# A change to a kernel

A Trainium2 kernel in raw Bass. Each change is traced through the code before it is run; then its result is given, and at the end why.

## The inputs

From the reference program:

~~~python
D_MODEL = 1024
BATCH = 1
SEQ = 256
DEPTH = 1
HEAD_DIM = 64
N_HEADS_FOX = 8
N_HEADS_MOBA = 8
FOX_WIDTH = N_HEADS_FOX * HEAD_DIM
MOBA_WIDTH = N_HEADS_MOBA * HEAD_DIM
MIX_WIDTH = FOX_WIDTH + MOBA_WIDTH
IN_WIDTH = 3 * FOX_WIDTH + 3 * MOBA_WIDTH + N_HEADS_FOX
Q_BLOCK = 128
MOBA_BLOCK = 256
MOBA_TOPK = 3
MOBA_Q_CHUNK = 64
NUM_BUCKETS = 32
MAX_DISTANCE = 128
N_EXPERTS = 32
TOP_K = 4
D_EXPERT = D_MODEL
SWIGLU_LIMIT = 7.0
SWIGLU_ALPHA = 1.702
EXPERT_ROW_BLOCK = 128
RMS_EPS = 1e-6
D_FF = 2816
F_GROUPS = 4
F_GROUP_CH = 128
F_WIDTH = F_GROUPS * F_GROUP_CH
DA_HEADS = 4
DA_HEAD_DIM = 64
DA_V_DIM = 2 * DA_HEAD_DIM
QK_WIDTH = DA_HEADS * 2 * DA_HEAD_DIM
V_WIDTH = DA_HEADS * DA_V_DIM
GATE_WIDTH = 2 * D_MODEL
IN_WIDTH_2 = F_WIDTH + 2 * QK_WIDTH + V_WIDTH + GATE_WIDTH
REL_BUCKETS = 32
REL_MAX_DIST = 128
NORM_EPS = 1e-6
SUBLN_EPS = 1e-5
_drawn_inputs = setup_inputs
def setup_inputs(seed=0):
    out = dict(first_inputs(seed))
    for name, value in second_inputs(seed + 1).items():
        if name != "x":
            out[name + "_2"] = value
    return out
def setup_inputs(seed=0):
    import zlib
    import numpy as np
    out = dict(_drawn_inputs(seed))
    spreads = {}
    factors = {'g_post_ffn': 3.39,
     'b_router': 2.841,
     'b_gate_up': 8.0,
     'b_down': 8.0,
     'ffn1_norm_2': 6.884,
     'mix_norm_2': 4.402,
     'lambda_q2_2': 37.52,
     'lambda_k2_2': 200.0,
     'subln_g_2': 179.325,
     'ffn2_norm_2': 29.562,
     'final_norm_2': 22.516,
     'rel_bias_2': 7.101,
     'lambda_k1_2': 4.118}
    for name, (base, spread) in spreads.items():
        noise = np.random.default_rng([zlib.crc32(name.encode()), seed]).standard_normal(out[name].shape)
        drawn = base * np.exp(spread * noise) if base else spread * noise
        out[name] = jnp.asarray(drawn.astype(out[name].dtype))
    for name, factor in factors.items():
        out[name] = (out[name] * factor).astype(out[name].dtype)
    return out
~~~

## The kernel

This version passes the check below. Parts that the changes do not touch are left out, as marked.

~~~python
import math
from contextlib import ExitStack
import concourse.bass as bass
import numpy as np
from concourse import mybir
F32 = mybir.dt.float32
F32R = mybir.dt.float32r
I32 = mybir.dt.int32
U32 = mybir.dt.uint32
ALU = mybir.AluOpType
ACT = mybir.ActivationFunctionType
AX = mybir.AxisListType.X
P = 128
T = 256
TT = T // P
D = 1024
KT = D // P
HALF = 512
DH = 64
# ... lines 20 to 60 left out
def two_blocks(nc, a, const1, const2, out):
    with ExitStack() as ctx:
# ... lines 63 to 69 left out
        def sem(name):
            if name not in sems:
                sems[name] = ctx.enter_context(nc.semaphore(name))
            return sems[name]
        PS = ctx.enter_context(nc.psum_tensor("PS", [P, 8, HALF], F32))
        ring = sb("ring", SLOTS * SLAB)
        ring_at = last_address(SLOTS * SLAB)
        X = sb("X", TT * D)[:, :].rearrange("p (t d) -> p t d", t=TT)
# ... lines 78 to 85 left out
        K1 = sb("ident", P)
# ... lines 87 to 89 left out
        VC = sb("veccols", 104)
        AB = sb("adacols", 32)
        ST = sb("stats", 96)
# ... lines 93 to 95 left out
        def area(off, *shape, parts=P):
            n = int(np.prod(shape))
            assert off + n <= ARENA_COLS
            v = arena[0:parts, off:off + n]
            if len(shape) == 2:
                v = v.rearrange("p (a b) -> p a b", a=shape[0])
            elif len(shape) == 3:
                v = v.rearrange("p (a b c) -> p a b c", a=shape[0], b=shape[1])
            return v
        ident = K1[:, :]
        ones = ONES[:, :]
        BIAS2 = area(0, 4, TT, T)
        GGF = area(2048, D)
        GGM = area(3072, D)
        SCORE_BANK = (0, 1, 5)
# ... lines 111 to 126 left out
        RB1 = area(4352, 8, parts=NE)
        VROWS = area(4480, P, parts=R_END)
        BK = area(12752, TT, T)
        FEX = area(10240, 3, 16)
        MIXT = XNf[:, :].rearrange("p (k t) -> p k t", k=KT)
        YS = area(3072, NGR, D)
        GA = [area(5120 + QC * c, QC) for c in range(NCH)]
        HIDT = [area(5120 + QC * c, 2, P) for c in range(NCH)]
        BGU = area(7168, 2 * D)
        XTE = [HTf[:, 1024 * g:1024 * (g + 1)].rearrange("p (k j) -> p k j", k=KT) for g in range(NGR)]
        SEL = [area(9216 + 256 * g, TT, GR) for g in range(NGR)]
        GC, SIG, UC = (area(9728 + QC * j, QC) for j in range(3))
        SG = [area(10496 + 256 * g, TT, GR) for g in range(NGR)]
        SGT = [area(11008 + 256 * g, T) for g in range(NGR)]
        POS = area(11520, NGR, TT, 33)
        GT = area(11652, TT, 33)
        BKM = area(11776, TT * T)
        ESEL = [area(12288 + CH * j, CH) for j in range(2)]
        WR = area(5120, KT, NE)
        BRR = area(5376, NE, parts=1)
        BDN = area(4096, D, parts=NE)
        GTT = area(5440, T, parts=NE)
        LG = area(5696, TT, NE)
        MK = area(5760, TT, NE)
        RT = area(5824, TT, 64)
        IXU = area(5952, TT, 8).bitcast(U32)
        NP = T + TT
        POS_RAW, POS_HI, POS_LO = (arena[:, 260 * j:260 * j + NP].bitcast(I32) for j in range(3))
        POS_HF, POS_LF = (arena[:, 780 + 260 * j:780 + 260 * j + NP] for j in range(2))
        REL = area(1300, TT, T)
        RTMP = area(0, TT, T)
        GS = area(4096, KT, T)
        HH = part("hidden_high", arena_at, 6144, FT * T)[:, :].rearrange("p (k t) -> p k t", k=FT)
        HL = part("hidden_low", ring_at, SLAB, FT * T)[:, :].rearrange("p (k t) -> p k t", k=FT)
        HTH = part("ht_high", ht_at, 0, KT * T)[:, :].rearrange("p (k t) -> p k t", k=KT)
        HTL = part("ht_low", arena_at, 2048, KT * T)[:, :].rearrange("p (k t) -> p k t", k=KT)
        WHf = part("weights_high", ring_at, 0, 4 * D)
        WLf = part("weights_low", ring_at, 4 * D, 4 * D)
        FNR = area(0, D)
        SGB = area(4096, KT, 2, T)
        QT2, KT2, V2 = area(8192, 4, T), area(9216, 4, T), area(10240, TT, HALF)
        CS = area(11264, TT, 2 * T)
        CC = area(12288, 2, P)
# ... lines 170 to 176 stand in the diff
        MT = HT
        LAMR = area(12800, 4, DH, parts=1)
        MG = area(3072, HALF)
        ADA, WIN, WOUT, MOE0 = [0, 1, 5, 6, 7, 8], [2, 3, 4], 9, 10
        FF1 = MOE0 + 3 * NE
        WIN2, WFA, WOUT2, FF2 = FF1 + 9, FF1 + 13, FF1 + 15, FF1 + 16
        N_SLABS = FF2 + 9
        stream = [*range(WIN2 + 2), WOUT2, *range(WIN2 + 2, WOUT2), *range(FF2, N_SLABS)]
        slot_of, full_count, slab_before, uses, last_in = {}, {}, {}, [0] * SLOTS, [None] * SLOTS
        turn = 0
        for g in stream:
            if g < FF1:
                slot = g % SLOTS
            elif g == WOUT2:
                slot = 1
            else:
                slot = 2 + turn % 2
                turn += 1
            uses[slot] += 1
            slot_of[g], full_count[g], slab_before[g] = slot, 16 * uses[slot], last_in[slot]
            last_in[slot] = g
        def slab_view(g):
            s = slot_of[g]
            return ring[:, s * SLAB:(s + 1) * SLAB].rearrange("p (k n) -> p k n", k=KT)
        def rows(w, k0, nk, n0, n):
            return w[k0 * P:(k0 + nk) * P, n0:n0 + n].rearrange("(k p) n -> p k n", p=P)
        sources = {}
        for part, g in enumerate(ADA):
            sources[g] = rows(a["w_ada"][0], 0, KT, part * D, D)
        for j, g in enumerate(WIN):
            sources[g] = rows(a["w_in"][0], 0, KT, j * D, D)
        sources[WOUT] = rows(a["w_out"][0], 0, KT, 0, D)
        for base, n in ((FF1, "ffn1"), (FF2, "ffn2")):
            for j in range(3):
                w = min(D, DFF - j * D)
                sources[base + 2 * j] = rows(a[n + "_wg_2"][0], 0, KT, j * D, w)
                sources[base + 2 * j + 1] = rows(a[n + "_wu_2"][0], 0, KT, j * D, w)
                sources[base + 6 + j] = rows(a[n + "_wd_2"][0], j * KT, w // P, 0, D)
        for j in range(4):
            sources[WIN2 + j] = rows(a["w_in_2"][0], 0, KT, j * D, D)
        sources[WFA] = rows(a["w_fourier_out_2"][0], 0, 4, 0, D)
        sources[WFA + 1] = rows(a["w_attn_out_2"][0], 0, 4, 0, D)
        sources[WOUT2] = rows(a["w_out_2"][0], 0, KT, 0, D)
# ... lines 220 to 277 left out
        q_units(WIN2, HALF, QT2, "scale")
        q_units(WIN2 + 1, 0, KT2, "copy")
# ... lines 280 to 302 left out
        def before(e, c=0):
# ... lines 304 to 402 left out
        def _(pool):
# ... lines 404 to 432 left out
            def link(ins):
                step[0] += 1
                ins.then_inc(sem("pool_step"), 1)
                pool.wait_ge(sem("pool_step"), step[0])
# ... lines 437 to 450 left out
            pool.memset(BIAS2, 0.0).then_inc(sem("buckets_ready"), 1)
# ... lines 452 to 455 left out
        def _(act):
# ... lines 457 to 460 left out
            def f(out_, in_, func=ACT.Copy, **kw):
                return nc.scalar.activation(out_, in_, func, **kw)
# ... lines 463 to 473 left out
            def copy_units(u0, u1):
                for u in units[u0:u1]:
# ... lines 476 to 486 left out
                    if u["op"] == "scale":
                        ins = nc.scalar.mul(u["dst"], src, DH ** -0.5)
# ... lines 489 to 491 left out
            def norm(k, scale, bias):
                for tt in range(TT):
# ... lines 494 to 497 left out
                    f(XN[:, tt, :], X[:, tt, :], ACT.Square, accum_out=ST[:, tt:tt + 1]).then_inc(sem("norm_ssq"), 1)
                    act.wait_ge(sem("norm_ms"), TT * k + tt + 1)
                    f(ST[:, 4 + tt:5 + tt], ST[:, 2 + tt:3 + tt], ACT.Sqrt).then_inc(sem("norm_root"), 1)
                if scale is None:
                    return
                if k >= 2:
                    if k != 3:
                        split_until(split[0] + 1)
                    for kt in range(KT):
                        act.wait_ge(sem("norm_turned"), KT // 2 * k + kt // 2 + 1)
                        f(HTH[:, kt, :], PS[:, kt // 2, (kt % 2) * T:(kt % 2 + 1) * T],
                          scale=scale[:, kt:kt + 1]).then_inc(sem("ht_high"), 1)
                    return
                for n, kt in enumerate((2, 3, 6, 7)):
                    act.wait_ge(sem("norm_turned"), KT // 2 * k + kt // 2 + 1)
                    src = PS[:, kt // 2, (kt % 2) * T:(kt % 2 + 1) * T]
                    if n == 0 and bias is not None:
                        act.wait_ge(sem("ada_cols"), 2 * (k + 1))
                    if bias is None:
                        ins = f(HT[:, kt, :], src, scale=scale[:, kt:kt + 1])
                    else:
                        ins = f(HT[:, kt, :], src, ACT.Identity, scale=scale[:, kt:kt + 1], bias=bias[:, kt:kt + 1])
                    ins.then_inc(sem("ht_A"), 1)
            def post_norm(k):
                for b in range(4):
                    f(XNf[:, b * HALF:(b + 1) * HALF], PS[:, 4 + b, :], ACT.Square,
                      accum_out=ST[:, 8 + b:9 + b]).then_inc(sem("post_ssq"), 1)
                for tt in range(TT):
                    act.wait_ge(sem("post_ms"), TT * k + tt + 1)
                    f(ST[:, 14 + tt:15 + tt], ST[:, 12 + tt:13 + tt], ACT.Sqrt).then_inc(sem("post_root"), 1)
# ... lines 528 to 532 left out
            f(FEX[:, 2, :], FEX[:, 0, :], ACT.Exp, scale=-1.0).then_inc(sem("forget_exp"), 1)
            act.wait_ge(sem("forget_one"), 1)
            f(FEX[:, 0, :], FEX[:, 2, :], ACT.Ln).then_inc(sem("forget_ln"), 1)
            for t in range(NHEAD + 2):
                if t < NHEAD:
# ... lines 538 to 542 left out
                    b, bank = t % 3, SCORE_BANK[t % 3]
                    f(PR[b][:, 0:P], PS[:, bank, 0:P], ACT.Exp, bias=ST[:, 16 + 2 * b:17 + 2 * b],
                      accum_out=ST[:, 22 + 2 * b:23 + 2 * b])
                    f(PR[b][:, P:3 * P], PS[:, bank, P:3 * P], ACT.Exp, bias=ST[:, 17 + 2 * b:18 + 2 * b],
                      accum_out=ST[:, 23 + 2 * b:24 + 2 * b]).then_inc(sem("att_exp"), 1)
# ... lines 548 to 556 left out
            for tt in range(TT):
                act.wait_ge(sem("router_max"), tt + 1)
                f(RT[:, tt, 16:20], RT[:, tt, 0:4], ACT.Exp, bias=RT[:, tt, 24:25],
                  accum_out=RT[:, tt, 25:26]).then_inc(sem("router_exp"), 1)
# ... lines 561 to 567 left out
                def body(g):
                    act.wait_ge(sem("xt_mm"), g_done(e, g))
                    f(XTE[g], PS[:, 0:2, :].rearrange("p b (k j) -> p (b k) j", k=KT // 2)).then_inc(sem("xt_sb"), 1)
                return body
            n0 = act.value_load(CNT[0:1, 0:1], min_val=0, max_val=T)
            groups(act, n0, 0, gathered(0), [sem("xt_sb")])
            with act.Fori(0, NE // 4) as i:
                for q in range(4):
                    e = i * 4 + q
                    n = load_count(act, e) if q == 0 else nn
                    def gate(c):
                        act.wait_ge(sem("gate_min"), done(e, c))
                        act.wait_ge(sem("gated"), before(e, c))
                        f(SIG, GC, ACT.Sigmoid, scale=1.702).then_inc(sem("sig"), 1)
                    chunks(act, n, e, gate, [sem("sig")])
                    nn = load_count(act, e + 1)
                    act.wait_ge(sem("up_mm"), done(e))
                    groups(act, nn, e + 1, gathered(e + 1), [sem("xt_sb")])
                    act.wait_ge(sem("combined"), g_before(e))
                    def selections(g):
                        act.wait_ge(sem("sgt_mm"), g_done(e, g))
                        f(SGT[g], PS[:, 3, 0:T]).then_inc(sem("sgt_sb"), 1)
                    groups(act, n, e, selections, [sem("sgt_sb")])
                    def turn(c):
                        act.wait_ge(sem("hidt_mm"), done(e, c))
                        f(HIDT[c], PS[:, 2 + c % 2, 0:2 * P].rearrange("p (k j) -> p k j", k=2)).then_inc(sem("hidt_sb"), 1)
                    chunks(act, n, e, turn, [sem("hidt_sb")])
                    def result(c):
                        act.wait_ge(sem("expert_down_mm"), done(e, c))
                        for t in (2, 3):
                            ins = f(result_tile(c, t), PS[CH * t:CH * (t + 1), c % 2, 0:QC])
                        ins.then_inc(sem("y_A"), 1)
                    act.wait_ge(sem("y_zero"), 1)
                    chunks(act, n, e, result, [sem("y_A")])
            act.wait_ge(sem("combined"), g_done(NE - 1))
            post_norm(1)
            norm(2, VC[:, R_F1:R_F1 + 8], None)
            copy_units(m1[0], m2[0])
            split_until(down_done[0] + 2)
            norm(3, VC[:, R_MN:R_MN + 8], None)
            copy_units(m2[0], m3[0])
            act.wait_ge(sem("lam_dots"), 1)
            f(ST[0:1, 76:78], ST[0:1, 74:76], ACT.Exp).then_inc(sem("lam_exp"), 1)
# ... lines 611 to 632 stand in the diff
                    f(PT2[:, s % 2, :], PS[:, 6 + s % 2, 0:T]).then_inc(sem("diff_turned_sb"), 1)
            act.wait_ge(sem("diff_mixed"), 8)
            for s in range(8):
                f(area(11264 + s * P, P), PS[:, 4 + s // 4, (s % 4) * P:(s % 4 + 1) * P], ACT.Square,
                  accum_out=ST[:, 40 + s:41 + s]).then_inc(sem("sub_ssq"), 1)
            act.wait_ge(sem("sub_ms"), 1)
            f(ST[:, 56:64], ST[:, 48:56], ACT.Sqrt).then_inc(sem("sub_root"), 1)
            act.wait_ge(sem("sub_turned"), 2)
            f(OT[:, 2:4, :], PS[:, 1, :].rearrange("p (h t) -> p h t", h=2), scale=ST[:, 73:74]).then_inc(sem("sub_sb"), 1)
            norm(4, VC[:, R_F2:R_F2 + 8], None)
            copy_units(m3[0], m4[0])
            split_until(len(pieces) - 1)
            norm(5, None, None)
        @block.tensor
        def _(pe):
            mm = nc.tensor.matmul
            def three(out_, lhs, rhs, first, last, **kw):
                mm(out_, lhs[0], rhs[0], start=first, stop=False, **kw)
                mm(out_, lhs[0], rhs[1], start=False, stop=False, **kw)
                return mm(out_, lhs[1], rhs[0], start=False, stop=last, **kw)
            def tok_piece(p, parts, kt0, bank_of, first, last):
                pe.wait_ge(sem("split_low"), p + 1)
                _, high, low = piece_views(p)
                for tt in range(TT):
                    for k in range(2):
                        t0 = slice(tt * P, (tt + 1) * P)
                        ins = three(PS[:, bank_of(tt), :], [x[:, kt0 + k, t0] for x in parts], (high[:, k, :], low[:, k, :]),
                                    first and k == 0, last and k == 1, skip_group_check=True)
                ins.then_inc(sem("piece_mm"), 1)
            def split_units(u0, u1):
                for u in units[u0:u1]:
                    prev = units[u["i"] - 4]
                    pe.wait_ge(sem("unit_" + prev["eng"]), prev["ordinal"])
                    if u["kind"] == "T":
                        p = u["pieces"][0]
                        pe.wait_ge(sem("split_low"), p + 1)
                        _, high, low = piece_views(p)
                        for k in range(KT):
                            ins = three(PS[:, u["i"] % 4, 0:T], (high[:, k, :], low[:, k, :]), (HTH[:, k, :], HTL[:, k, :]),
                                        k == 0, k == KT - 1)
                        ins.then_inc(sem("piece_mm"), 1)
                    elif u["tt"] == 1:
                        for n, p in enumerate(u["pieces"]):
                            tok_piece(p, (HTH, HTL), 2 * n, lambda tt: (u["i"] - 1 + tt) % 4, n == 0, n == 3)
            def unit_products(u0, u1):
                for u in units[u0:u1]:
# ... lines 679 to 683 left out
                    w, bank = slab_view(u["slab"]), PS[:, u["i"] % 4, :]
                    for k in range(KT):
                        if u["kind"] == "T":
                            ins = mm(bank[:, 0:T], w[:, k, u["n0"]:u["n0"] + P], HT[:, k, :], start=k == 0, stop=k == KT - 1)
                        else:
                            ins = mm(bank, HT[:, k, u["tt"] * P:(u["tt"] + 1) * P], w[:, k, u["n0"]:u["n0"] + HALF],
                                     start=k == 0, stop=k == KT - 1)
                    ins.then_inc(sem("unit_mm"), 1)
            def norm(k):
                for tt in range(TT):
                    pe.wait_ge(sem("xn"), TT * k + tt + 1)
                    for kt in range(KT):
                        o = (kt % 2) * T + tt * P
                        ins = nc.tensor.transpose(PS[:, kt // 2, o:o + P], XN[:, tt, kt * P:(kt + 1) * P], ident)
                        if tt == 1 and kt % 2:
# ... lines 699 to 704 left out
            def by_token(lhs, g, s):
                w = slab_view(g)
                for tt in range(TT):
                    for h in range(2):
                        for k in range(KT):
                            ins = mm(PS[:, 4 + 2 * tt + h, :], lhs[:, k, tt * P:(tt + 1) * P],
# ... lines 711 to 715 left out
            def ada_rows(part):
# ... lines 717 to 720 left out
                for k in range(KT):
                    for t in range(QUARTERS):
                        ins = mm(PS[CH * t:CH * t + 1, 6, 0:QC], COND[:, k:k + 1], w[:, k, t * QC:(t + 1) * QC],
                                 start=k == 0, stop=k == KT - 1)
                ins.then_inc(sem("ada_rows_mm"), 1)
            def ada_cols(part):
# ... lines 727 to 732 left out
                for j in range(8):
                    ins = mm(PS[:, 7, j:j + 1], row[:, j * P:(j + 1) * P], ones[0:1, 0:1], start=True, stop=True)
                ins.then_inc(sem("ada_cols_mm"), 1)
            def ada_spread(part, h):
# ... lines 737 to 741 left out
                mm(PS[:, 7, :], ones[0:1, :], MR[1][:, h * HALF:(h + 1) * HALF], start=True,
# ... lines 743 to 745 left out
            nc.tensor.transpose(PS[:, 7, 0:R_END], VROWS, ident[0:R_END, 0:R_END]).then_inc(sem("vec_mm"), 1)
            pe.wait_ge(sem("oh_in"), 32)
            mm(PS[0:8, 5, 0:T], RB1, OH, start=True, stop=True).then_inc(sem("trow_mm"), 1)
# ... lines 749 to 761 left out
            for tt in range(TT):
                for k in range(KT):
                    mm(PS[:, 7, tt * 8:tt * 8 + 8], HT[:, k, tt * P:(tt + 1) * P], WF[:, k, :], start=k == 0, stop=False)
                ins = mm(PS[:, 7, tt * 8:tt * 8 + 8], ones[0:1, :], BROW, start=False, stop=True)
# ... lines 766 to 768 left out
            for tt in range(TT):
                ins = mm(PS[0:8, 7, 0:T], FEX[:, 1, tt * 8:tt * 8 + 8], TRI[:, tt, :], start=tt == 0, stop=tt == 1)
# ... lines 771 to 778 left out
            for t in range(NHEAD + 3):
                if t < NHEAD:
                    b, kind, j, o = SCORE_BANK[t % 3], t // 8, (t % 8) // 2, DH * (t % 2)
# ... lines 782 to 785 left out
                    q, k_ = QT[kind][o:o + DH, j, :], KTT[kind][o:o + DH, j, :]
                    for qt in range(TT):
                        keys = P * (qt + 1)
                        bank = PS[:, b, P * qt:P * qt + keys]
                        mm(bank, q[:, qt * P:(qt + 1) * P], k_[:, 0:keys], start=True, stop=False)
                        if kind == 0:
                            mm(bank, ident[0:8, t:t + 1].to_broadcast([8, P]), NCUM[:, 0:keys], start=False, stop=False)
                            ins = mm(bank[:, qt * P:keys], ident, MASK, start=False, stop=True)
                        else:
                            ins = mm(bank, FLIP, TOEP[:, t - 8, T - keys:T], start=False, stop=True)
# ... lines 796 to 798 left out
                if t >= 3:
# ... lines 800 to 803 left out
                    o, kind, col = DH * (h % 2), h // 8, (h % 8) * DH
                    pt, y = PRT[h % 2], PS[DH * (h % 2):DH * (h % 2) + DH, 4, :]
                    mm(y[:, 0:P], V[kind][:, 0, col:col + DH], pt[:, 0:P], start=True, stop=True)
                    mm(y[:, P:T], V[kind][:, 0, col:col + DH], pt[:, P:2 * P], start=True, stop=False)
                    mm(y[:, P:T], V[kind][:, 1, col:col + DH], pt[:, 2 * P:3 * P], start=False,
                       stop=True).then_inc(sem("att_mixed"), 1)
                if 2 <= t < NHEAD + 2:
# ... lines 811 to 814 left out
                    for n in range(3):
                        ins = nc.tensor.transpose(PS[:, 2 + h % 2, n * P:(n + 1) * P], PR[h % 3][:, n * P:(n + 1) * P], ident)
# ... lines 817 to 823 left out
            for tt in range(TT):
                for k in range(KT):
                    mm(PS[:, 4, tt * NE:(tt + 1) * NE], HT[:, k, tt * P:(tt + 1) * P], WR[:, k, :], start=k == 0, stop=False)
                ins = mm(PS[:, 4, tt * NE:(tt + 1) * NE], ones[0:1, :], BRR, start=False, stop=True)
            ins.then_inc(sem("router_mm"), 1)
            for tt in range(TT):
                for h in range(2):
                    for k in range(4):
                        ins = nc.tensor.transpose(PS[:, 2 * tt + h, k * P:(k + 1) * P], HT[:, 4 * h + k, tt * P:(tt + 1) * P], ident)
                    ins.then_inc(sem("htok_mm"), 1)
            pe.wait_ge(sem("chosen"), 1)
            mm(PS[:, 5, 0:NE], TRI[:, 0, 0:P], MK[:, 0, :], start=True, stop=True)
            mm(PS[:, 5, NE:2 * NE], TRI[:, 0, P:T], MK[:, 0, :], start=True, stop=False)
            mm(PS[:, 5, NE:2 * NE], TRI[:, 1, P:T], MK[:, 1, :], start=False, stop=True)
            mm(PS[0:1, 5, 2 * NE:3 * NE], ones[:, 0:1], MK[:, 0, :], start=True, stop=False)
            mm(PS[0:1, 5, 2 * NE:3 * NE], ones[:, 0:1], MK[:, 1, :], start=False, stop=True).then_inc(sem("rank_mm"), 1)
            for tt in range(TT):
                ins = nc.tensor.transpose(PS[0:NE, 6, tt * P:(tt + 1) * P], GT[:, tt, 0:NE], ident)
# ... lines 842 to 845 left out
            for tt in range(TT):
                for h in range(2):
                    ins = mm(PS[:, 4 + 2 * tt + h, :], GTT[:, tt * P:(tt + 1) * P], BDN[:, h * HALF:(h + 1) * HALF],
# ... lines 849 to 854 left out
            def gather(e):
                def body(g):
# ... lines 857 to 859 left out
                    for k in range(KT):
                        for tt in range(TT):
                            ins = mm(PS[:, k // 4, (k % 4) * GR:(k % 4 + 1) * GR], XN[:, tt, k * P:(k + 1) * P],
# ... lines 863 to 865 left out
            def quarters(bank, lhs, w, bias=None):
                if bias is not None:
                    col0, selector = bias
                    for t in range(QUARTERS):
                        mm(PS[CH * t:CH * (t + 1), bank, 0:QC], selector, BGU[:, col0 + t * QC:col0 + (t + 1) * QC],
                           start=True, stop=False)
                for k in range(KT):
                    for t in range(QUARTERS):
                        ins = mm(PS[CH * t:CH * (t + 1), bank, 0:QC], lhs(k), w[:, k, t * QC:(t + 1) * QC],
                                 start=bias is None and k == 0, stop=k == KT - 1)
# ... lines 876 to 883 left out
            with pe.Fori(0, NE // 4) as i:
                for q in range(4):
# ... lines 886 to 908 left out
                    def selections(g):
# ... lines 910 to 912 left out
                        for tt in range(TT):
                            ins = nc.tensor.transpose(PS[:, 3, tt * P:(tt + 1) * P], SG[g][:, tt, :], ident)
                        ins.then_inc(sem("sgt_mm"), 1)
                    groups(pe, n, e, selections, [sem("sgt_mm")])
                    def turn(c):
# ... lines 918 to 922 left out
                        for j in range(2):
                            ins = nc.tensor.transpose(PS[:, 2 + c % 2, j * P:(j + 1) * P], GA[c][:, j * P:(j + 1) * P], ident)
# ... lines 925 to 935 left out
                    chunks(pe, n, e, down, [sem("expert_down_mm")])
                    if q < 3:
                        n_after = load_count(pe, e + 2)
                    def combine(g):
                        last = GR // CH * (g + 1) - 1
                        pe.wait_ge(sem("sgt_sb"), g_done(e, g))
                        pe.wait_ge(sem("y_D"), done(e, last))
                        pe.wait_ge(sem("y_A"), done(e, last))
                        for tt in range(TT):
                            for h in range(2):
                                ins = mm(PS[:, 4 + 2 * tt + h, :], SGT[g][:, tt * P:(tt + 1) * P],
                                         YS[:, g, h * HALF:(h + 1) * HALF], start=False, stop=False, skip_group_check=True)
                        ins.then_inc(sem("combined"), 1)
                    groups(pe, n, e, combine, [sem("combined")])
            def down_products(b):
                for j, slab_pieces in enumerate(down_pieces[b]):
                    pe.wait_ge(sem("hid_low"), FT * b + min(FT, KT * (j + 1)))
                    for n, p in enumerate(slab_pieces):
                        kt0, h = KT * j + n // 2 * 2, n % 2
                        tok_piece(p, (HH, HL), kt0, lambda tt: 4 + 2 * tt + h, kt0 == 0, kt0 == FT - 2)
            norm(2)
            split_units(m1[0], m2[0])
            down_products(0)
            norm(3)
            split_units(m2[0], m3[0])
            pe.wait_ge(sem("four_in"), 32)
            pe.wait_ge(sem("unit_A"), m3[1])
            pe.wait_ge(sem("unit_D"), m3[2])
            for g in range(5):
                if g < 4:
                    if g >= 2:
                        pe.wait_ge(sem("four_pos_sb"), g - 1)
                    for st in range(TT):
                        ins = mm(PS[:, 4 + g % 2, :], U2[:, st, g * P:(g + 1) * P], CS[:, st, :], start=st == 0, stop=st == 1)
                    ins.then_inc(sem("four_pos_mm"), 1)
                if g >= 1:
                    h = g - 1
                    pe.wait_ge(sem("four_pos_sb"), h + 1)
                    if h >= 2:
                        pe.wait_ge(sem("four_sb"), h - 1)
                    for c in range(2):
                        ins = mm(PS[:, 6 + h % 2, 0:T], CC[:, c, :], GF[h % 2][:, c * T:(c + 1) * T], start=c == 0, stop=c == 1)
                    ins.then_inc(sem("four_mm"), 1)
# ... lines 979 to 1010 stand in the diff
                for tt in range(TT):
                    o = (h % 2) * T + tt * P
                    ins = nc.tensor.transpose(PS[:, h // 2, o:o + P], ON[:, tt, h, :], ident)
                if h % 2:
                    ins.then_inc(sem("sub_turned"), 1)
            slab_wait(pe, WFA)
            slab_wait(pe, WFA + 1)
            pe.wait_ge(sem("sub_sb"), 1)
            pe.wait_ge(sem("sub_sb_D"), 1)
            for j in range(KT):
                if j >= 4:
                    pe.wait_ge(sem("merged"), j - 3)
                for br, src in enumerate((YT, OT)):
                    w = slab_view(WFA + br)
                    for k in range(4):
                        ins = mm(PS[:, 4 + j % 4, br * T:(br + 1) * T], w[:, k, j * P:(j + 1) * P], src[:, k, :],
                                 start=k == 0, stop=k == 3)
                ins.then_inc(sem("branches_mm"), 1)
            pe.wait_ge(sem("merged"), KT)
            slab_wait(pe, WOUT2)
            by_token(MT, WOUT2, sem("wo_mm"))
            norm(4)
            split_units(m3[0], m4[0])
            down_products(1)
        @block.vector
        def _(dve):
            v = nc.vector
            step = [0]
            def link(ins):
                step[0] += 1
                ins.then_inc(sem("dve_step"), 1)
                dve.wait_ge(sem("dve_step"), step[0])
            def stt(out_, in0, scalar, in1, op0, op1):
                return v.scalar_tensor_tensor(out=out_, in0=in0, scalar=scalar, in1=in1, op0=op0, op1=op1)
            split = [0]
            def split_until(p):
                while split[0] <= p:
                    q = split[0]
                    dve.wait_ge(sem("split_high"), q + 1)
                    if q >= 4:
                        dve.wait_ge(sem("piece_mm"), q - 3)
                    w, high, low = piece_views(q)
                    v.tensor_tensor(low, w, high, ALU.subtract).then_inc(sem("split_low"), 1)
# ... lines 1054 to 1057 left out
            def copy_units(u0, u1):
                waiting = None
                for u in units[u0:u1]:
# ... lines 1061 to 1078 left out
                    if u["op"] == "scale":
                        ins = v.tensor_scalar(u["dst"], src, DH ** -0.5, None, ALU.mult)
# ... lines 1081 to 1085 left out
            def row_scale(k, tt):
                n = TT * k + tt + 1
                dve.wait_ge(sem("norm_ssq"), n)
                v.tensor_scalar(ST[:, 2 + tt:3 + tt], ST[:, tt:tt + 1], 1.0 / D, 1e-6, ALU.mult, ALU.add).then_inc(sem("norm_ms"), 1)
                dve.wait_ge(sem("norm_root"), n)
                link(v.reciprocal(ST[:, 6 + tt:7 + tt], ST[:, 4 + tt:5 + tt]))
            def norm(k, scale, bias, add=None):
                for tt in range(TT):
# ... lines 1094 to 1096 left out
                    v.tensor_scalar(XN[:, tt, :], X[:, tt, :], ST[:, 6 + tt:7 + tt], None, ALU.mult).then_inc(sem("xn"), 1)
# ... lines 1098 to 1103 left out
                if k >= 2:
                    if k != 3:
                        split_until(split[0] + 1)
                    for kt in range(KT):
                        dve.wait_ge(sem("ht_high"), KT * (k - 2) + (kt | 1) + 1)
                        stt(HTL[:, kt, :], PS[:, kt // 2, (kt % 2) * T:(kt % 2 + 1) * T], scale[:, kt:kt + 1],
                            HTH[:, kt, :], ALU.mult, ALU.subtract).then_inc(sem("ht_low"), 1)
                    return
                for kt in (0, 1, 4, 5):
                    dve.wait_ge(sem("norm_turned"), KT // 2 * k + kt // 2 + 1)
                    src = PS[:, kt // 2, (kt % 2) * T:(kt % 2 + 1) * T]
                    if bias is None:
                        ins = v.tensor_scalar(HT[:, kt, :], src, scale[:, kt:kt + 1], None, ALU.mult)
                    else:
                        ins = v.tensor_scalar(HT[:, kt, :], src, scale[:, kt:kt + 1], bias[:, kt:kt + 1], ALU.mult, ALU.add)
                    ins.then_inc(sem("ht_D"), 1)
            def post_norm(k, gg):
                for tt in range(TT):
                    m, r = ST[:, 12 + tt:13 + tt], ST[:, 88 + tt:89 + tt]
                    dve.wait_ge(sem("post_ssq"), 4 * k + 2 * tt + 2)
                    link(v.tensor_tensor(m, ST[:, 8 + 2 * tt:9 + 2 * tt], ST[:, 9 + 2 * tt:10 + 2 * tt], ALU.add))
                    v.tensor_scalar(m, m, 1.0 / D, 1e-6, ALU.mult, ALU.add).then_inc(sem("post_ms"), 1)
                    dve.wait_ge(sem("post_root"), TT * k + tt + 1)
                    link(v.reciprocal(r, ST[:, 14 + tt:15 + tt]))
# ... lines 1128 to 1156 left out
            def ada_cols(part):
                n = {0: 1, 1: 2, 3: 3, 4: 4}[part]
                dve.wait_ge(sem("ada_cols_mm"), n)
                bias = VC[:, R_ADA + 8 * part:R_ADA + 8 * part + 8]
                dst = AB[:, 8 * (n - 1):8 * n]
                ins = v.tensor_tensor(dst, PS[:, 7, 0:8], bias, ALU.add)
# ... lines 1163 to 1179 left out
            link(v.tensor_scalar(ST[:, 73:74], VC[:, R_SUB:R_SUB + 1], 1.0 - LAMBDA_INIT, None, ALU.mult))
# ... lines 1181 to 1196 left out
            for t in range(NHEAD + 3):
                if t < NHEAD:
                    b, bank = t % 3, SCORE_BANK[t % 3]
                    m = ST[:, 16 + 2 * b:18 + 2 * b]
                    dve.wait_ge(sem("att_mm"), t + 1)
                    v.tensor_reduce(m[:, 0:1], PS[:, bank, 0:P], AX, ALU.max)
                    link(v.tensor_reduce(m[:, 1:2], PS[:, bank, P:3 * P], AX, ALU.max))
# ... lines 1204 to 1207 left out
                if 1 <= t <= NHEAD:
# ... lines 1209 to 1211 left out
                    r = ST[:, 28 + 2 * b:30 + 2 * b]
                    link(v.reciprocal(r, ST[:, 22 + 2 * b:24 + 2 * b]))
# ... lines 1214 to 1216 left out
                if t >= 3:
                    h = t - 3
                    o = DH * (h % 2)
                    dve.wait_ge(sem("att_mixed"), h + 1)
                    v.tensor_copy(MIXT[o:o + DH, h // 2, :], PS[o:o + DH, 4, 0:T]).then_inc(sem("att_out"), 1)
# ... lines 1222 to 1226 left out
            for tt in range(TT):
# ... lines 1228 to 1233 left out
                link(v.reciprocal(r[:, 26:27], r[:, 25:26]))
# ... lines 1235 to 1277 left out
            v.tensor_scalar(ESEL[0], ones[:, 0:CH], ident[:, 0:1], None, ALU.mult).then_inc(sem("esel"), 1)
# ... lines 1279 to 1281 left out
            with dve.Fori(0, NE // 4) as i:
                for q in range(4):
# ... lines 1284 to 1296 left out
                    v.tensor_scalar(ESEL[(q + 1) % 2], ones[:, 0:CH], ident[:, bass.ds(e + 1, 1)], None,
# ... lines 1298 to 1309 left out
                        dve.wait_ge(sem("up_mm"), done(e, c))
                        dve.wait_ge(sem("hid"), before(e, c))
                        v.tensor_scalar(UC, PS[:, 2 + c % 2, 0:QC], 7.0, -7.0, ALU.min, ALU.max).then_inc(sem("up_clip"), 1)
                        dve.wait_ge(sem("up_clip"), done(e, c))
                        dve.wait_ge(sem("gated"), done(e, c))
                        stt(GA[c], UC, 1.0, GA[c], ALU.add, ALU.mult).then_inc(sem("hid"), 1)
                    chunks(dve, n, e, up, [sem("up_clip"), sem("hid")])
                    dve.wait_ge(sem("combined"), g_before(e))
                    def result(c):
                        dve.wait_ge(sem("expert_down_mm"), done(e, c))
                        for t in (0, 1):
                            ins = v.tensor_copy(result_tile(c, t), PS[CH * t:CH * (t + 1), c % 2, 0:QC])
                        ins.then_inc(sem("y_D"), 1)
                    chunks(dve, n, e, result, [sem("y_D")])
                    dve.wait_ge(sem("buckets_ready"), 1)
                    dve.wait_ge(sem("bias2"), e * 2 + 1)
                    v.tensor_scalar(BKM, BK.rearrange("p a b -> p (a b)"), IOTA[:, bass.ds(e, 1)], None,
                                    ALU.is_equal).then_inc(sem("bias2"), 1)
                    dve.wait_ge(sem("bias2"), e * 2 + 2)
                    for h in range(4):
                        acc = BIAS2[:, h, :, :].rearrange("p a b -> p (a b)")
                        ins = stt(acc, BKM, VALS[:, bass.ds(e * 4 + h, 1)], acc, ALU.mult, ALU.add)
                    ins.then_inc(sem("bias2"), 1)
            post_norm(1, GGF)
            norm(2, VC[:, R_F1:R_F1 + 8], None)
            copy_units(m1[0], m2[0])
            split_until(down_done[0] + 2)
            norm(3, VC[:, R_MN:R_MN + 8], None, add_result(0.5, None, "piece_mm", down_done[0]))
            copy_units(m2[0], m3[0])
            dve.wait_ge(sem("lam_in"), 64)
            for j in range(2):
                link(v.tensor_tensor(LAMR[:, 2 * j, :], LAMR[:, 2 * j, :], LAMR[:, 2 * j + 1, :], ALU.mult))
                ins = v.tensor_reduce(ST[0:1, 74 + j:75 + j], LAMR[:, 2 * j, :], AX, ALU.add)
            ins.then_inc(sem("lam_dots"), 1)
            dve.wait_ge(sem("lam_exp"), 1)
            link(v.tensor_tensor(ST[0:1, 78:79], ST[0:1, 76:77], ST[0:1, 77:78], ALU.subtract))
            v.tensor_scalar(ST[0:1, 79:80], ST[0:1, 78:79], -1.0, -LAMBDA_INIT, ALU.mult, ALU.add).then_inc(sem("lam_row"), 1)
            for g in range(4):
                dve.wait_ge(sem("four_pos_mm"), g + 1)
                if g >= 2:
                    dve.wait_ge(sem("four_mm"), g - 1)
                v.tensor_copy(GF[g % 2], PS[:, 4 + g % 2, :]).then_inc(sem("four_pos_sb"), 1)
            dve.wait_ge(sem("lam_mm"), 1)
# ... lines 1353 to 1368 stand in the diff
            v.tensor_scalar(ST[:, 48:56], ST[:, 40:48], 1.0 / P, 1e-5, ALU.mult, ALU.add).then_inc(sem("sub_ms"), 1)
            dve.wait_ge(sem("sub_root"), 1)
            link(v.reciprocal(ST[:, 64:72], ST[:, 56:64]))
            for qt in range(TT):
                for h in range(4):
                    ins = v.tensor_scalar(ON[:, qt, h, :], PS[:, 4 + qt, h * P:(h + 1) * P],
                                          ST[:, 64 + 4 * qt + h:65 + 4 * qt + h], None, ALU.mult)
                ins.then_inc(sem("sub_norm"), 1)
            dve.wait_ge(sem("sub_turned"), 1)
            v.tensor_scalar(OT[:, 0:2, :], PS[:, 0, :].rearrange("p (h t) -> p h t", h=2), ST[:, 73:74], None,
                            ALU.mult).then_inc(sem("sub_sb_D"), 1)
            for j in range(KT):
                dve.wait_ge(sem("branches_mm"), j + 1)
                if j:
                    dve.wait_ge(sem("merged"), j)
                link(v.tensor_tensor(MG, PS[:, 4 + j % 4, :], SGB[:, j, :, :].rearrange("p a b -> p (a b)"), ALU.mult))
                v.tensor_tensor(MT[:, j, :], MG[:, 0:T], MG[:, T:2 * T], ALU.add).then_inc(sem("merged"), 1)
            norm(4, VC[:, R_F2:R_F2 + 8], None, add_result(1.0, 2, "wo_mm", 2))
            copy_units(m3[0], m4[0])
            split_until(len(pieces) - 1)
            add = add_result(0.5, None, "piece_mm", down_done[1])
            for tt in range(TT):
                add(tt)
                row_scale(5, tt)
                if tt == 0:
                    dve.wait_ge(sem("fnr_in"), 16)
                stt(XN[:, tt, :], X[:, tt, :], ST[:, 6 + tt:7 + tt], FNR, ALU.mult, ALU.mult).then_inc(sem("result_ready"), 1)
NAMES = ["x", "c", "w_ada", "b_ada", "g_pre_mix", "g_post_mix", "w_in", "b_forget", "rel_bias", "w_out", "g_pre_ffn",
         "g_post_ffn", "w_router", "b_router", "w_gate_up", "b_gate_up", "w_down", "b_down", "positions_2",
         "rel_bias_2", "ffn1_norm_2", "ffn1_wg_2", "ffn1_wu_2", "ffn1_wd_2", "mix_norm_2", "w_in_2", "lambda_q1_2",
         "lambda_k1_2", "lambda_q2_2", "lambda_k2_2", "subln_g_2", "w_fourier_out_2", "w_attn_out_2", "w_out_2",
         "ffn2_norm_2", "ffn2_wg_2", "ffn2_wu_2", "ffn2_wd_2", "final_norm_2"]
def kernel(**inputs):
    import concourse.bacc as bacc
    from concourse.bass_utils import run_bass_kernel_spmd
    nc = bacc.Bacc("TRN2", target_bir_lowering=False, num_devices=1)
    arrays = {n: np.ascontiguousarray(inputs[n]) for n in NAMES}
    arrays["tables"], arrays["fourier_tables"] = tables()
    aps = {n: nc.dram_tensor("in_" + n, x.shape, mybir.dt.from_np(x.dtype), kind="ExternalInput").ap()
           for n, x in arrays.items()}
    out = nc.dram_tensor("out", (1, T, D), F32, kind="ExternalOutput").ap()
    two_blocks(nc, aps, aps["tables"], aps["fourier_tables"], out)
    r = run_bass_kernel_spmd(nc, [{"in_" + n: x for n, x in arrays.items()}], core_ids=[0])
    return r.results[0]["out"]
~~~

## The check

Each version is built for the chip and then run in the instruction-level simulator with its race detector on. The run must end, and the outputs must be finite and agree with the reference within bounds. A version can fail by a data race, a semaphore race, a deadlock, NaN or inf, wrong values, a read of memory that it has not written, or a refusal by the build. The simulator fills memory that was never written with NaN and refuses most reads of bytes that still belong to an earlier tile.

## Change 1, to the kernel above

~~~diff
--- before.py
+++ after.py
@@ -170,7 +170,7 @@
         YT = area(2048, 4, T)
         U2 = XNf[:, 0:1024].rearrange("p (t n) -> p t n", t=TT)
         GF = [XNf[:, 1024:1536], XNf[:, 1536:2048]]
-        PA, PB = area(11264, TT, T), area(11776, TT, T)
+        PD = [area(11264, 2, T), area(11776, 2, T), area(3072, 2, T)]
         PT2 = area(12288, TT, T)
         ON = XNf[:, 0:1024].rearrange("p (t h v) -> p t h v", t=TT, h=4)
         OT = XNf[:, 1024:2048].rearrange("p (h t) -> p h t", h=4)
@@ -611,22 +611,22 @@
             for g in range(4):
                 act.wait_ge(sem("four_mm"), g + 1)
                 f(YT[:, g, :], PS[:, 6 + g % 2, 0:T]).then_inc(sem("four_sb"), 1)
-            for t in range(8 + 1):
+            for t in range(8 + 2):
                 if t < 8:
-                    b = t % 2
+                    b = t % 3
                     act.wait_ge(sem("diff_max"), t + 1)
-                    if t >= 2:
-                        act.wait_ge(sem("diff_turned"), t - 1)
-                    else:
+                    if t >= 3:
+                        act.wait_ge(sem("diff_turned"), t - 2)
+                    if t == 0:
                         act.wait_ge(sem("four_sb"), 4)
                         act.wait_ge(sem("four_mm"), 4)
                     for c in range(2):
-                        ins = f((PA, PB)[b][:, c, :], PS[:, 2 * b + c, 0:T], ACT.Exp,
-                                bias=ST[:, 28 + 2 * b + c:29 + 2 * b + c],
-                                accum_out=ST[:, 32 + 2 * b + c:33 + 2 * b + c])
+                        ins = f(PD[b][:, c, :], PS[:, b, c * T:(c + 1) * T], ACT.Exp,
+                                bias=ST[:, 16 + 2 * b + c:17 + 2 * b + c],
+                                accum_out=ST[:, 22 + 2 * b + c:23 + 2 * b + c])
                     ins.then_inc(sem("diff_exp"), 1)
-                if 1 <= t < 9:
-                    s = t - 1
+                if t >= 2:
+                    s = t - 2
                     act.wait_ge(sem("diff_turned"), s + 1)
                     if s >= 2:
                         act.wait_ge(sem("diff_mixed"), s - 1)
@@ -979,32 +979,32 @@
             pe.wait_ge(sem("lam_row"), 1)
             pe.wait_ge(sem("four_sb"), 4)
             mm(PS[:, 7, 0:1], ones[0:1, :], ST[0:1, 79:80], start=True, stop=True).then_inc(sem("lam_mm"), 1)
-            for t in range(8 + 2):
+            for t in range(8 + 3):
                 if t < 8:
-                    b, h, qt = t % 2, t // 2, t % 2
-                    if t >= 2:
-                        pe.wait_ge(sem("diff_exp"), t - 1)
+                    h, qt = t // 2, t % 2
+                    if t >= 3:
+                        pe.wait_ge(sem("diff_exp"), t - 2)
                     for c in range(2):
-                        bank = PS[:, 2 * b + c, 0:T]
+                        bank = PS[:, t % 3, c * T:(c + 1) * T]
                         mm(bank, QT2[DH * c:DH * c + DH, h, qt * P:(qt + 1) * P], KT2[DH * c:DH * c + DH, h, :],
                            start=True, stop=False)
                         ins = mm(bank, ident, BIAS2[:, h, qt, :], start=False, stop=True)
                     ins.then_inc(sem("diff_mm"), 1)
-                if t >= 2:
-                    s = t - 2
+                if t >= 3:
+                    s = t - 3
                     pe.wait_ge(sem("diff_turned_sb"), s + 1)
                     for kt in range(2):
                         ins = mm(PS[:, 4 + s % 2, (s // 2) * P:(s // 2 + 1) * P], PT2[:, s % 2, kt * P:(kt + 1) * P],
                                  V2[:, kt, (s // 2) * P:(s // 2 + 1) * P], start=kt == 0, stop=kt == 1)
                     ins.then_inc(sem("diff_mixed"), 1)
-                if 1 <= t < 9:
-                    s = t - 1
+                if 2 <= t < 10:
+                    s = t - 2
                     pe.wait_ge(sem("diff_norm"), s + 1)
                     if s >= 2:
                         pe.wait_ge(sem("diff_turned_sb"), s - 1)
                     for kt in range(2):
                         ins = nc.tensor.transpose(PS[:, 6 + s % 2, kt * P:(kt + 1) * P],
-                                                  (PA, PB)[s % 2][:, 0, kt * P:(kt + 1) * P], ident)
+                                                  PD[s % 3][:, 0, kt * P:(kt + 1) * P], ident)
                     ins.then_inc(sem("diff_turned"), 1)
             pe.wait_ge(sem("sub_norm"), 2)
             for h in range(4):
@@ -1353,16 +1353,16 @@
             link(v.tensor_copy(ST[:, 72:73], PS[:, 7, 0:1]))
             for t in range(8 + 1):
                 if t < 8:
-                    b = t % 2
-                    m = ST[:, 28 + 2 * b:30 + 2 * b]
+                    b = t % 3
+                    m = ST[:, 16 + 2 * b:18 + 2 * b]
                     dve.wait_ge(sem("diff_mm"), t + 1)
-                    link(v.tensor_reduce(m, PS[:, 2 * b:2 * b + 2, 0:T], AX, ALU.max))
+                    link(v.tensor_reduce(m, PS[:, b, :].rearrange("p (c k) -> p c k", c=2), AX, ALU.max))
                     v.tensor_scalar(m, m, -1.0, None, ALU.mult).then_inc(sem("diff_max"), 1)
                 if t >= 1:
                     s = t - 1
-                    pr, r = (PA, PB)[s % 2], ST[:, 36 + 2 * (s % 2):38 + 2 * (s % 2)]
+                    pr, r = PD[s % 3], ST[:, 28 + 2 * (s % 3):30 + 2 * (s % 3)]
                     dve.wait_ge(sem("diff_exp"), s + 1)
-                    link(v.reciprocal(r, ST[:, 32 + 2 * (s % 2):34 + 2 * (s % 2)]))
+                    link(v.reciprocal(r, ST[:, 22 + 2 * (s % 3):24 + 2 * (s % 3)]))
                     link(v.tensor_scalar(pr[:, 1, :], pr[:, 1, :], r[:, 1:2], ST[:, 72:73], ALU.mult, ALU.mult))
                     stt(pr[:, 0, :], pr[:, 0, :], r[:, 0:1], pr[:, 1, :], ALU.mult, ALU.add).then_inc(sem("diff_norm"), 1)
             dve.wait_ge(sem("sub_ssq"), 8)
~~~

### Trace

**Step 1. The hunks.**
- Hunk 1 replaces `PA, PB` with three buffers `PD`. Their arena columns are 11264–11775, 11776–12287 and 3072–3583.
- Hunk 2 (Activation queue) runs 10 trips with `b = t % 3`. It reads scores from `PS[:, b, c*T:(c+1)*T]`, takes biases from ST 16–21 and writes sums to ST 22–27. The PT2 copy moves to `s = t - 2`.
- Hunk 3 (PE) runs 11 trips. Scores go to bank `t % 3`, with both components in one bank. Mixing takes `s = t - 3` and transposes take `s = t - 2`.
- Hunk 4 (DVE) keeps 9 trips. It takes the max over one bank, keeps maxima in ST 16–21, sums in 22–27 and reciprocals in 28–33.

**Step 2. Is the third buffer free?** Columns 3072–3583 lie inside HTL (`arena_at, 2048, KT * T`, columns 2048–4095) and under `MG = area(3072, HALF)`. Neighbours are YT at 2048–3071 and SGB from 4096, so neither touches it. GGM and YS belong to the first block.

HTL is read by `split_units(m2[0], m3[0])`, which stands on the PE before the Fourier loop. The PE wait `unit_A >= m3[1]` follows those products, and `four_mm` is incremented by later matmuls. The Trainium skill's TensorE page says matmuls start and complete in program order, so `four_mm` reaching 4 implies the HTL reads are over. The Activation queue waits for that at t=0, two trips before its first write of PD[2] at t=2. HTL's own DVE writes precede the PE reads through `ht_low`.

On the other side, DVE writes MG only after `branches_mm`. The PE issues that after all transposes and after `sub_norm`. HTL is rewritten in `norm(4)`, later still. The slot is free on the printed lines; queues whose lines are left out cannot be inspected.

**Step 3. PD[0] and PD[1] over CS.** CS covers 11264–12287 and is last read by `four_pos_mm` matmuls, before the fourth `four_mm`. The wait now stands only at t=0. Does t=1 need it too? The Activation queue has already passed it, and the semaphore never drops. After the loop `area(11264 + s * P, P)` is overwritten, but only behind `act.wait_ge(sem("diff_mixed"), 8)`, which follows every transpose.

**Step 4. Two groups in one bank.** For t=0 the order is: component 0 with `start=True`, then ident with `stop=True`, both into columns 0–255; then component 1 with `start=True` into columns 256–511. Its start clears the written bits of the whole bank. Does that lose component 0? By the Trainium skill's PSUM page only bits are cleared, not data, and component 0's last accumulation precedes it. Component 1's ident product finds its own bits set and adds. The finished values stand.

The components use rows 0–63 and 64–127. Could two row tiles write the bank together? A full 128-row ident matmul separates them: the bias product lies between the component 0 and component 1 products. The next trip goes to another bank.

**Step 5. Score banks before and during the loop.** Banks 0–2 were last used by units (`u["i"] % 4`). Waits `unit_A >= m3[1]` and `unit_D >= m3[2]` cover the copies out. Trips 0, 1 and 2 then fill banks 0, 1 and 2 with no reuse. Trip 3 returns to bank 0 with `diff_exp >= 1`, meaning exp 0 is finished; exp 0 itself followed `diff_max >= 1`, after the DVE reduce. Trip 7 uses bank 1 with `diff_exp >= 5`, covering exp 4. DVE reducing t+1 and Activation reading t are in different banks. Within one bank `diff_max` orders them. No collision there.

**Step 6. Shapes.** `PS[:, b, :]` is [128, 512] and becomes [128, 2, 256]; its max over X gives [128, 2], matching `m`. There is one PSUM input. Each exp writes 256 columns of `PD[b][:, c, :]`, so both halves are filled before DVE reads them. Transposes take `PD[s % 3][:, 0, ...]`, where the combined result lies.

**Step 7. Statistics columns.** The ranges 16–21, 22–27 and 28–33 do not meet 40–79, 0–15 or 88–89. Indices agree across engines: trip 2 has maxima at 20–21, sums at 26–27 and r at 32–33. At t=3 DVE rewrites 16–17; by then iteration 2 had waited `diff_exp >= 2`, past exp 0. Activation rewrites 22–23 at t=3 after `diff_turned >= 1`; that transpose waited `diff_norm >= 1`, after DVE's linked reciprocal. The same chain frees PD[0] from both DVE and PE.

**Step 8. Can the deeper pipeline lock?**
- t=0–2: PE issues scores 0, 1, 2, then waits `diff_norm >= 1`. DVE does max 0, max 1, waits `diff_exp >= 1` and produces norm 0. Activation runs exp 0, 1, 2, then needs `diff_turned >= 1`, which PE now gives.
- t=3: PE scores need `diff_exp >= 1`; mix 0 needs `diff_turned_sb >= 1` from Activation trip 2; transpose 1 needs `diff_norm >= 2` from DVE trip 2.
- t=5: Activation exp 5 needs `diff_turned >= 3`, from PE trip 4. Its copy 3 needs `diff_turned >= 4` from PE trip 5 and `diff_mixed >= 2` from PE trip 4. PE mix 2 in trip 5 needs copy 2, from Activation trip 4. Every dependence points to an earlier trip or an earlier part of the same trip.
- End: PE trip 9 does mix 6 (copy 6 is in Activation trip 8) and transpose 7 (`diff_norm >= 8` from DVE trip 8). Activation trip 9 copies 7, and PE trip 10 mixes 7. All counts reach 8, as `diff_mixed >= 8` requires.

**Step 9. PT2 and banks 4–7.** Copy s overwrites PT2[s % 2] after `diff_mixed >= s - 1`, past mix s−2. Transpose s overwrites bank 6 + s % 2 after `diff_turned_sb >= s - 1`, past copy s−2. For s=0 and 1, `four_sb >= 4` has passed. Does the `lam` value in bank 7 survive? DVE reads it in a linked copy before its loop, and transpose 1 waits `diff_norm >= 2`, later in DVE order. CC under PT2 is finished by `four_mm >= 4`. Banks 0–1 reused by the `sub_turned` transposes wait on `sub_norm`, which lies behind all exps.

**Step 10. Semaphore discipline.** Each `diff_` semaphore still has one incrementing engine and rises to 8. No wait disappears without a replacement: the reuse distance of three matches `t - 2` in both the PE and Activation waits.

**Step 11. Weighing.** No printed line yields a fault. The riskiest access is the exp into PD[2] at columns 3072–3583 over HTL, closed by `act.wait_ge(sem("four_mm"), 4)` at t=0. What remains is use of those columns, or of the old names, in left-out lines. The forecast is that the version passes.

Verdict before the run: it passes the check (chance of passing: 90 in 100).

### Result

The version failed with a data race.

~~~text
PsumBankConflict: PSUM bank conflict (core 0): PE WRITE(PS) and the earlier PE WRITE(PS) both use PSUM bank 0, partitions 0-31, and nothing orders them: the earlier instruction is PE instruction #8439 and engine PE is only synchronized with PE instructions through #8437. PSUM collision: two Tensor Engine matmuls from different row tiles (stationary operands at SBUF partitions 0 and 64, tiling mode 64x128) write the same PSUM bank quadrant (partitions 0-127 and 0-127) without ordering. The PE array runs different row tiles of one tiling mode concurrently; on trn2 this is NRT error 1004 (PSUM_COLLISION) at 4 or more fp32 columns per matmul and silently wrong sums at 1-2 columns.
Prior Instruction I-10757 :  PE Matmult out=[dt.float32@PS_set:[[4096, 128], [1, 256]]] in=[dt.float32@arena_set+9216:[[13270, 64], [1, 256]], dt.float32@arena_set+8192:[[13270, 64], [1, 128]]] start_tensor_calc=True stop_tensor_calc=False tile_size=(64, 128) tile_position=(0, 0) 
Current Instruction I-10759 :  PE Matmult out=[dt.float32@PS_set+256:[[4096, 128], [1, 256]]] in=[dt.float32@arena_set+858496:[[13270, 64], [1, 256]], dt.float32@arena_set+857472:[[13270, 64], [1, 128]]] start_tensor_calc=True stop_tensor_calc=False tile_size=(64, 128) tile_position=(64, 0) 
~~~

## Trying a fix

The message names two PE writes at t=0: PE instruction #8439, the component 0 score product (stationary rows at partition 0), and the component 1 product (partition 64, `PS_set+256`). Both use 64x128 row tiles and all quadrants of bank 0. Hunk 3 brought them together with `PS[:, t % 3, c * T:(c + 1) * T]`; the old `2 * b + c` gave each component its own bank. Step 4 took the full-height `ident` product between them as a separator, but it is no wait: PE is synchronized only through #8437. A repair must order component 0's product before component 1's in all eight trips. Six separate banks are not free beside banks 4 to 7, so a completion wait after component 0's bias product keeps the three-bank rotation. Reuse across trips is already ordered by `diff_exp`.

~~~diff
--- before.py
+++ after.py
@@ -990,4 +990,7 @@
                            start=True, stop=False)
                         ins = mm(bank, ident, BIAS2[:, h, qt, :], start=False, stop=True)
+                        if c == 0:
+                            ins.then_inc(sem("diff_half"), 1)
+                            pe.wait_ge(sem("diff_half"), t + 1)
                     ins.then_inc(sem("diff_mm"), 1)
                 if t >= 3:
~~~

The increment hangs on component 0's `ident` product, which completes after its score product, so the wait covers both before component 1 starts. The count reaches t + 1 in trip t, and the next increment follows the wait, so neither a deadlock nor a semaphore race should come. One more semaphore is needed, likely within the 256 on the core, of which some are reserved. What remains is a fault that the early stop hid, for example on columns 3072 to 3583 in left-out lines. Chance of passing: 88 in 100.

The patched version passed the check.

The run confirms that waiting on component 0's completion removes the conflict, and that no second fault stood behind it in the check; the patched version was not run on a chip. The patch cures the fault with a real completion wait and keeps the three buffers and three score banks. It gives up any overlap between component 0's products and component 1's in each of the eight trips. The printed lines show no other place to mend.

## Why change 1 failed

The deciding rule stands in the message and on the Trainium skill's PSUM page: different row tiles must not write one bank quadrant at the same time, and software has to order them. Queue order on the PE does not do that. Before the change, the separate banks of `PS[:, 2 * b + c, 0:T]` protected the pair. An increment attached to a matmul fires when it completes, so the added wait is a real ordering.

On trn2, writes from two row tiles that overlap in one bank quadrant raise error 1004 or give silently wrong sums. The simulator run does not show whether the full-height `ident` product between these two would keep them apart on a chip, and no chip run is shown, so the harm here is unclear.

The trace in hindsight. Step 4 went wrong. It found the right pair, rows 0–63 and 64–127 in one bank, and asked the right question. It then closed it with "A full 128-row ident matmul separates them", with nothing to show that such a matmul orders two row tiles. The missing test was to look for a `wait_ge` inside the printed `for c in range(2)` loop of hunk 3, where there is none.

Step 5's "No collision there" holds for the DVE and Activation accesses it compares, but it did not look again at the two PE writes. Step 11's "No printed line yields a fault" was false: the fault stands in that loop, and not in the exp into PD[2] that step 11 ranked as riskiest. Step 4's account of the written bits and the waits recounted in steps 7 and 8 hold, and the patched version passed with them unchanged.

To carry over. When a change packs matmul outputs into one PSUM bank, compare the start partitions of their stationary operands; if they are different row tiles of one tiling mode and the outputs share a partition quadrant, require a wait on the first one's completion or an explicit drain between them, or separate banks, and do not accept an intervening matmul as the ordering.
